# A change to a kernel

A Trainium2 kernel in Tile for eight cores. Each change is traced through the code before it is run; then its result is given, and at the end why.

## The inputs

From the reference program:

~~~python
D_MODEL = 1024
BATCH = 1
SEQ = 512
DEPTH = 1
MIX_WIDTH = 512
RG_BLOCKS = 8
RG_BLOCK = MIX_WIDTH // RG_BLOCKS
RG_C = 8.0
CONV_WIDTH = 4
SB_HEADS = 8
SB_HEAD_DIM = MIX_WIDTH // SB_HEADS
Q_BLOCK = 128
HG_HEADS = 4
HG_KEY_DIM = MIX_WIDTH // HG_HEADS
HG_VAL_DIM = MIX_WIDTH // HG_HEADS
HG_CHUNK = 64
D_FF = 4 * D_MODEL
N_BRANCH = 3
N_NORMS = 4
EPS = 1e-6
LB_FLOOR = 1e-30
IN_WIDTHS = (MIX_WIDTH,) * 8 + (D_MODEL,) * 3
D_IN = 8 * MIX_WIDTH + 3 * D_MODEL
kernel_name = "hybrid_rglru_stickbreak_hgrn2_trunk"
_drawn_inputs = setup_float32
def setup_float32(seed: int = 0) -> dict:
    key = jax.random.key(0)
    ks = jax.random.split(key, 20)
    f32 = jnp.float32
    nrm = lambda k, s: jax.random.normal(k, s, f32)
    x = nrm(ks[0], (BATCH, SEQ, D_MODEL))
    ln_gains = 1.0 + 0.02 * nrm(ks[1], (DEPTH, N_NORMS, D_MODEL))
    w_in = nrm(ks[2], (DEPTH, D_MODEL, D_IN)) * D_MODEL ** -0.5
    conv_w = nrm(ks[3], (DEPTH, CONV_WIDTH, MIX_WIDTH)) * CONV_WIDTH ** -0.5
    conv_b = 0.01 * nrm(ks[4], (DEPTH, MIX_WIDTH))
    rg_w_a = nrm(ks[5], (DEPTH, RG_BLOCKS, RG_BLOCK, RG_BLOCK)) * RG_BLOCK ** -0.5
    rg_b_a = 0.01 * nrm(ks[6], (DEPTH, MIX_WIDTH))
    rg_w_x = nrm(ks[7], (DEPTH, RG_BLOCKS, RG_BLOCK, RG_BLOCK)) * RG_BLOCK ** -0.5
    rg_b_x = 0.01 * nrm(ks[8], (DEPTH, MIX_WIDTH))
    u = jax.random.uniform(ks[9], (DEPTH, MIX_WIDTH), f32, minval=0.9, maxval=0.999)
    p = u ** (1.0 / RG_C)
    rg_lambda = jnp.log(p) - jnp.log1p(-p)
    lb_logits = 0.1 * nrm(ks[10], (DEPTH, MIX_WIDTH))
    hgrn_norm = 1.0 + 0.02 * nrm(ks[11], (DEPTH, HG_VAL_DIM))
    w_branch = nrm(ks[12], (DEPTH, N_BRANCH, MIX_WIDTH, D_MODEL)) * MIX_WIDTH ** -0.5
    w_out = nrm(ks[13], (DEPTH, D_MODEL, D_MODEL)) * D_MODEL ** -0.5
    w_up = nrm(ks[14], (DEPTH, D_MODEL, D_FF)) * D_MODEL ** -0.5
    w_down = nrm(ks[15], (DEPTH, D_FF, D_MODEL)) * D_FF ** -0.5
    return {"x": x, "ln_gains": ln_gains, "w_in": w_in, "conv_w": conv_w, "conv_b": conv_b,
            "rg_w_a": rg_w_a, "rg_b_a": rg_b_a, "rg_w_x": rg_w_x, "rg_b_x": rg_b_x,
            "rg_lambda": rg_lambda, "lb_logits": lb_logits, "hgrn_norm": hgrn_norm,
            "w_branch": w_branch, "w_out": w_out, "w_up": w_up, "w_down": w_down}
def setup_float32(seed=0):
    import zlib
    import numpy as np
    out = dict(_drawn_inputs(seed))
    spreads = {}
    factors = {}
    for name, (base, spread) in spreads.items():
        noise = np.random.default_rng([zlib.crc32(name.encode()), seed]).standard_normal(out[name].shape)
        drawn = base * np.exp(spread * noise) if base else spread * noise
        out[name] = __import__('jax').numpy.asarray(drawn.astype(out[name].dtype))
    for name, factor in factors.items():
        out[name] = (out[name] * factor).astype(out[name].dtype)
    return out
def setup_inputs():
    return {k: jnp.asarray(v).astype(jnp.bfloat16) for k, v in setup_float32(0).items()}
~~~

## The kernel

This version passes the check below. Lines that stand in the diff are not repeated here, as marked.

~~~python
import math
from concourse import mybir
import concourse.bass as bass
from concourse.masks import make_identity
bf = mybir.dt.bfloat16
f32 = mybir.dt.float32
AF = mybir.ActivationFunctionType
ALU = mybir.AluOpType
G8 = [list(range(8))]
ALLC = ("core_a", "core_b", "hbm")
def input_shard_spec():
    return {
        "w_up": (None, None, ALLC),
        "w_down": (None, ALLC, None),
        "conv_w": (None, None, ALLC),
        "conv_b": (None, ALLC),
        "rg_w_a": (None, ALLC, None, None),
        "rg_w_x": (None, ALLC, None, None),
        "rg_b_a": (None, ALLC),
        "rg_b_x": (None, ALLC),
        "rg_lambda": (None, ALLC),
        "hgrn_norm": (None, "hbm"),
    }
def kernel(tc, ins, outs):
    nc = tc.nc
    out = outs[0]
    ds = bass.ds
    V, S, P, T = nc.vector, nc.scalar, nc.gpsimd, nc.tensor
    x = ins["x"][0]
    w_in = ins["w_in"][0]
    with tc.sbuf_pool(name="sb", bufs=1) as sb, tc.psum_pool(name="ps", bufs=6) as pp, \
            tc.psum_pool(name="acc", bufs=1) as pa, \
            tc.manual_schedule(engines={mybir.EngineType.PE, mybir.EngineType.Activation, mybir.EngineType.Pool}):
        def ps(shape, dt=f32):
            return pp.tile(shape, dt, name="bank")
# ... lines 36 to 42 stand in the diff
        win = sb.tile([128, 8, 1024], bf, name="win", tag="big16")
        head = pid // 2
        def wload(eng, c0, n, off):
            eng.dma_start(out=win[:, :, c0:c0 + n],
                          in_=w_in[:, ds(off, n)].rearrange("(k p) n -> p k n", p=128))
        g0 = sb.tile([128, 8], bf, name="g0")
        cw = sb.tile([64, 4], bf, name="cw")
        cb = sb.tile([128, 1], bf, name="cb")
        bax = sb.tile([128, 1], bf, name="bax")
# ... lines 52 to 59 stand in the diff
        wload(nc.sync, 384, 64, pid * 64 + 512)
        wload(nc.sync, 448, 64, pid * 64 + 1024)
        wload(nc.sync, 512, 64, pid * 64)
        wload(nc.sync, 576, 64, pid * 64 + 3584)
        wload(nc.sync, 640, 384, pid * 384 + 4096)
        with nc.allow_non_contiguous_dma(reason="small per-channel vectors"):
            nc.sync.dma_start(out=cw[:], in_=ins["conv_w"][0].rearrange("k p -> p k"))
            for h in range(2):
                nc.sync.dma_start(out=cb[h * 64:(h + 1) * 64, :], in_=ins["conv_b"][0].rearrange("(p o) -> p o", o=1))
            nc.sync.dma_start(out=bax[0:64, :], in_=ins["rg_b_a"][0].rearrange("(p o) -> p o", o=1))
            nc.sync.dma_start(out=bax[64:128, :], in_=ins["rg_b_x"][0].rearrange("(p o) -> p o", o=1))
            nc.sync.dma_start(out=hgn[64:128, :], in_=ins["hgrn_norm"][0].rearrange("(p o) -> p o", o=1))
        nc.sync.dma_start(out=wax[:, 0:64], in_=ins["rg_w_a"][0, 0])
        nc.sync.dma_start(out=wax[:, 64:128], in_=ins["rg_w_x"][0, 0])
        wb = sb.tile([128, 3, 4, 1024], bf, name="wb", tag="big24")
        for br in range(3):
            nc.sync.dma_start(out=wb[:, br], in_=ins["w_branch"][0, br].rearrange("(j p) n -> p j n", p=128))
# ... lines 77 to 87 stand in the diff
        nc.sync.dma_start(out=wd[:], in_=ins["w_down"][0].rearrange("(k p) n -> p k n", p=128))
        zerom = sb.tile([128, 512], bf, name="zerom")
        V.memset(zerom[:], 0.0)
        nhalf = sb.tile([128, 1], f32, name="nhalf")
        P.memset(nhalf[:], -0.5)
        ident = sb.tile([128, 128], bf, name="ident")
        make_identity(nc, ident[:])
        negm = sb.tile([128, 128], bf, name="negm")
        P.affine_select(out=negm[:], in_=zerom[:, 0:128], pattern=[[-1, 128]], compare_op=ALU.is_gt, fill=-1e30,
                        base=0, channel_multiplier=1)
        onesm = sb.tile([128, 128], bf, name="onesm")
        V.memset(onesm[:], 1.0)
        masks = sb.tile([128, 6, 128], bf, name="masks")
        V.memset(masks[:, 1:6, :], 0.0)
        A3 = sb.tile([128, 4, 128], bf, name="A3")
        V.memset(A3[:], 0.0)
        epst = sb.tile([128, 1], f32, name="epst")
        V.memset(epst[:], 1e-6)
        warm = ps([128, 512])
        for _ in range(22):
            T.matmul(warm[:], zerom[:, 0:128], zerom[:], start=True, stop=True)
        dsg = sb.tile([128, 1], f32, name="dsg")
        S.activation(out=dsg[:], in_=zerom[:, 0:1], func=AF.Exp)
        g0f = sb.tile([128, 8], f32, name="g0f")
        V.tensor_copy(out=g0f[:], in_=g0[:])
        hT = sb.tile([128, 8, 512], bf, name="hT", tag="big8")
        fps = ps([128, 512])
        qps = ps([128, 512])
        vi = sb.tile([128, 4, 128], bf, name="vi")
        vps = ps([128, 4, 128])
        def stats(b):
            junk = sb.tile([128, 1024], bf, name="junk", bufs=2)
            ssq = sb.tile([128, 1], f32, name=f"ssq{b}")
            S.activation(out=junk[:], in_=xb[b][:], func=AF.Square, accum_out=ssq[:])
            ms = sb.tile([128, 1], f32, name=f"ms{b}")
            V.tensor_scalar(out=ms[:], in0=ssq[:], scalar1=1.0 / 1024, scalar2=1e-6, op0=ALU.mult, op1=ALU.add)
            inv = sb.tile([128, 1], f32, name=f"inv{b}")
            P.tensor_tensor(out=inv[:], in0=ms[:], in1=nhalf[:], op=ALU.pow)
            return inv
        invs = [stats(b) for b in range(4)]
        def norm_block(b):
            xs = sb.tile([128, 1024], bf, name="xs", bufs=2)
            V.tensor_scalar(out=xs[:], in0=xb[b][:], scalar1=invs[b][:], scalar2=None, op0=ALU.mult)
            tp = ps([128, 8, 128], bf)
            for k in range(8):
                T.transpose(tp[:, k, :], xs[:, k * 128:(k + 1) * 128], ident[:])
            if b == 1:
                for k in range(8):
                    S.activation(out=hT[:, k, b * 128:(b + 1) * 128], in_=tp[:, k, :], func=AF.Copy,
                                 scale=g0f[:, k:k + 1])
            else:
                V.tensor_tensor(out=hT[:, :, b * 128:(b + 1) * 128], in0=tp[:],
                                in1=g0f[:, :, None].to_broadcast([128, 8, 128]), op=ALU.mult)
        def fq(b, pst, c0):
            t = slice(b * 128, (b + 1) * 128)
            for k in range(8):
                T.matmul(pst[:, t], win[:, k, c0:c0 + 128], hT[:, k, t], start=(k == 0), stop=(k == 7))
        def vv(b):
            t = slice(b * 128, (b + 1) * 128)
            for k in range(8):
                T.matmul(vps[:, b, :], hT[:, k, t], win[:, k, 256:384], start=(k == 0), stop=(k == 7))
        def proj(c0):
            p_ = ps([128, 512])
            for k in range(8):
                T.matmul(p_[:], win[:, k, c0:c0 + 128], hT[:, k, :], start=(k == 0), stop=(k == 7))
            return p_
        norm_block(0)
        norm_block(1)
        fq(0, fps, 0)
        norm_block(2)
        fq(1, fps, 0)
        fq(0, qps, 128)
        norm_block(3)
        fq(1, qps, 128)
        fq(2, fps, 0)
        fq(2, qps, 128)
        vv(0)
        vv(1)
        fq(3, fps, 0)
        fq(3, qps, 128)
        vv(2)
        vv(3)
        lamf = sb.tile([64, 1], f32, name="lamf")
        V.tensor_copy(out=lamf[:], in_=lam[:])
        la = sb.tile([64, 1], f32, name="la")
        S.activation(out=la[:], in_=lamf[:], func=AF.Abs)
        S.activation(out=la[:], in_=la[:], func=AF.Exp, scale=-1.0)
        S.activation(out=la[:], in_=la[:], func=AF.Ln, bias=1.0)
        P.tensor_copy(out=masks[:, 0, :], in_=ident[:])
        for i in range(5):
            m = 1 << i
            v = masks[:, 1 + i, :].rearrange("p (n two m) -> p n two m", two=2, m=m)[:, :, 1, :]
            o = onesm[:].rearrange("p (n two m) -> p n two m", two=2, m=m)[:, :, 1, :]
            n = 128 // (2 * m)
            P.affine_select(out=v, in_=o, pattern=[[-2 * m, n], [0, m]], compare_op=ALU.is_ge, fill=0.0,
                            base=0, channel_multiplier=1)
            P.affine_select(out=v, in_=v, pattern=[[2 * m, n], [0, m]], compare_op=ALU.is_gt, fill=0.0,
                            base=m, channel_multiplier=-1)
        sf = sb.tile([128, 512], f32, name="sf")
        S.activation(out=sf[:], in_=fps[:], func=AF.Sigmoid)
        kk = sb.tile([128, 512], bf, name="kk")
        S.activation(out=kk[:], in_=fps[:], func=AF.Sigmoid, scale=-1.0)
        sq = sb.tile([128, 512], bf, name="sq")
        S.activation(out=sq[:], in_=qps[:], func=AF.Sigmoid)
        S.copy(out=vi[:], in_=vps[:])
        E = sb.tile([128, 512], f32, name="E1")
        V.tensor_scalar(out=E[:], in0=sf[:], scalar1=1e-30, scalar2=None, op0=ALU.add)
        qq = sb.tile([128, 512], bf, name="qq")
        V.tensor_tensor(out=qq[:], in0=qps[:], in1=sq[:], op=ALU.mult)
        Qr = sb.tile([128, 512], f32, name="Qr")
        V.tensor_tensor(out=Qr[:], in0=qq[:], in1=E[:], op=ALU.mult)
        Kr = sb.tile([128, 512], f32, name="Kr")
        P.tensor_copy(out=Kr[:], in_=kk[:])
        qkps = proj(384)
        rgps = proj(512)
        Lt = {}
        def level(m):
            nonlocal E
            L = sb.tile([128, 512], bf, name=f"L{m}")
            Lv = L[:].rearrange("p (n two m) -> p n two m", two=2, m=m)
            Qv = Qr[:].rearrange("p (n two m) -> p n two m", two=2, m=m)
            Kv = Kr[:].rearrange("p (n two m) -> p n two m", two=2, m=m)
            P.tensor_copy(out=Lv[:, :, 0, :], in_=Kv[:, :, 0, :])
            S.copy(out=Lv[:, :, 1, :], in_=Qv[:, :, 1, :])
            Lt[m] = L
            if m < 256:
                n = 512 // (2 * m)
                Ev = E[:].rearrange("p (n two) -> p n two", two=2)
                P.tensor_tensor(out=Kv[:, :, 0, :], in0=Kv[:, :, 0, :],
                                in1=Ev[:, :, 1:2].to_broadcast([128, n, m]), op=ALU.mult)
                V.tensor_tensor(out=Qv[:, :, 1, :], in0=Qv[:, :, 1, :],
                                in1=Ev[:, :, 0:1].to_broadcast([128, n, m]), op=ALU.mult)
# ... lines 220 to 242 stand in the diff
        for k in range(4):
            V.tensor_scalar(out=dg[:, k, :].rearrange("p (h f) -> p h f", h=2),
                            in0=ident[0:64, 0:64][:, None, :].to_broadcast([64, 2, 64]), scalar1=cwf[:, k:k + 1],
                            scalar2=None, op0=ALU.mult)
        cbf = sb.tile([128, 1], f32, name="cbf")
        V.tensor_copy(out=cbf[:], in_=cb[:])
        baxf = sb.tile([128, 1], f32, name="baxf")
        V.tensor_copy(out=baxf[:], in_=bax[:])
        lm = sb.tile([64, 1], f32, name="lm")
        V.tensor_scalar(out=lm[:], in0=lamf[:], scalar1=-1.0, scalar2=0.0, op0=ALU.mult, op1=ALU.max)
        chalf = sb.tile([64, 1], f32, name="chalf")
# ... lines 254 to 259 stand in the diff
            for tb, off in parts:
                n = 128 * (tb + 1)
                T.matmul(zp[:, off:off + n], qT[:, tb * 128:(tb + 1) * 128], kT[:, 0:n], start=True, stop=True,
# ... lines 263 to 314 stand in the diff
            T.matmul(ops[:, tblk * 128:(tblk + 1) * 128], vi[:, sblk, 64:128], A[:, col:col + 128],
                     start=False, stop=True, skip_group_check=True)
        def scores(lt, rt):
            sc = ps([128, 4, 128])
            for b in range(4):
                t = slice(b * 128, (b + 1) * 128)
                T.matmul(sc[:, b, :], lt[:, t], rt[:, t], start=True, stop=True)
            return sc
        def masked(i, sc):
            A = sb.tile([128, 512], bf, name="A", bufs=4)
            V.tensor_tensor(out=A[:].rearrange("p (b t) -> p b t", b=4), in0=sc[:],
                            in1=masks[:, i:i + 1, :].to_broadcast([128, 4, 128]), op=ALU.mult)
            return A
        def av4(A):
            for b in range(4):
# ... lines 330 to 343 stand in the diff
        order = [(3, s) for s in range(4)] + [(2, s) for s in range(3)] + [(0, 0)] + [(1, s) for s in range(2)]
        where = {p: i for i, p in enumerate(order)}
        for lo, hi in ((0, 8), (8, 10)):
            wtp = ps([128, hi - lo, 128], bf)
            for i in range(lo, hi):
# ... lines 349 to 514 stand in the diff
~~~

## The check

Each version is built for the chip and then run in the instruction-level simulator with its race detector on. The run must end, and the outputs must be finite and agree with the reference within bounds. A version can fail by a data race, a semaphore race, a deadlock, NaN or inf, wrong values, a read of memory that it has not written, or a refusal by the build. The simulator fills memory that was never written with NaN and refuses most reads of bytes that still belong to an earlier tile. Tile gives a tile its slot at its first write; tiles of one tag take their slots in the order in which the code first writes them, while other ready work may be reordered; a deadlock over slots is found when the kernel is built.

## Change 1, to the kernel above

~~~diff
--- before.py
+++ after.py
@@ -36,7 +36,7 @@
         xb = [sb.tile([128, 1024], bf, name=f"xin{b}") for b in range(4)]
         lam = sb.tile([64, 1], bf, name="lam")
         with nc.allow_non_contiguous_dma(reason="small per-channel vectors"):
-            nc.scalar.dma_start(out=lam[:], in_=ins["rg_lambda"][0].rearrange("(p o) -> p o", o=1))
+            nc.gpsimd.dma_start(out=lam[:], in_=ins["rg_lambda"][0].rearrange("(p o) -> p o", o=1))
         for b in range(4):
             nc.sync.dma_start(out=xb[b][:], in_=x[b * 128:(b + 1) * 128, :])
         pid = nc.partition_id()
@@ -52,8 +52,8 @@
         hgn = sb.tile([128, 1], bf, name="hgn")
         wax = sb.tile([64, 128], bf, name="wax")
         with nc.allow_non_contiguous_dma(reason="small per-channel vectors"):
-            nc.scalar.dma_start(out=g0[:], in_=ins["ln_gains"][0, 0].rearrange("(k p) -> p k", p=128))
-        wload(nc.scalar, 0, 128, head * 128 + 2560)
+            nc.gpsimd.dma_start(out=g0[:], in_=ins["ln_gains"][0, 0].rearrange("(k p) -> p k", p=128))
+        wload(nc.sync, 0, 128, head * 128 + 2560)
         wload(nc.sync, 128, 128, head * 128 + 2048)
         wload(nc.sync, 256, 64, pid * 64 + 1536)
         wload(nc.sync, 320, 64, pid * 64 + 3072)
@@ -77,11 +77,15 @@
         wo = sb.tile([128, 8, 1024], bf, name="wo")
         nc.sync.dma_start(out=wo[:], in_=ins["w_out"][0].rearrange("(k p) n -> p k n", p=128))
         xo = sb.tile([128, 512], bf, name="xo")
-        gb = sb.tile([128, 3, 512], bf, name="gb")
+        gb = sb.tile([128, 2, 512], bf, name="gb")
         for h in range(2):
             nc.sync.dma_start(out=xo[h * 64:(h + 1) * 64, :], in_=x[ds(pid * 64, 64), h * 512:(h + 1) * 512])
             nc.sync.dma_start(out=gb[h * 64:(h + 1) * 64],
-                              in_=ins["ln_gains"][0, 1:4, h * 512:(h + 1) * 512][None].to_broadcast([64, 3, 512]))
+                              in_=ins["ln_gains"][0, 1:3, h * 512:(h + 1) * 512][None].to_broadcast([64, 2, 512]))
+        g3 = sb.tile([128, 256], bf, name="g3")
+        for q in range(4):
+            nc.sync.dma_start(out=g3[q * 32:(q + 1) * 32],
+                              in_=ins["ln_gains"][0, 3:4, q * 256:(q + 1) * 256].to_broadcast([32, 256]))
         wu = sb.tile([128, 8, 512], bf, name="wu")
         nc.sync.dma_start(out=wu[:], in_=ins["w_up"][0].rearrange("(k p) n -> p k n", p=128))
         wd = sb.tile([128, 4, 1024], bf, name="wd")
@@ -220,23 +224,26 @@
                 E2 = sb.tile([128, n], f32, name=f"E{2 * m}")
                 V.tensor_tensor(out=E2[:], in0=Ev[:, :, 0], in1=Ev[:, :, 1], op=ALU.mult)
                 E = E2
-        y = sb.tile([64, 4, 512], bf, name="y")
+        yab = sb.tile([64, 2, 512], bf, name="yab")
+        yog = sb.tile([64, 2, 512], bf, name="yog")
         gt = sb.tile([128, 3, 512], bf, name="gt")
+        gr = sb.tile([128, 8, 3, 64], bf, name="gr")
+        yabr = sb.tile([64, 8, 2, 64], bf, name="yabr")
+        yogr = sb.tile([64, 8, 2, 64], bf, name="yogr")
+        coll = tc.collective(replica_groups=G8, shared_outs=[gr[:], yabr[:], yogr[:]], sems=3, stream="a")
+        cc = coll.__enter__()
+        def a2a(i, dst, src):
+            inc = cc.remote_dma_broadcast_einops(dst[:], src[:].rearrange("p c (s f) -> p c s f", s=8),
+                                                 remote_sem=cc.sems[i], rearrange="R p c S f -> S p R c f")
+            cc.wait_inc(cc.sems[i], inc, acquire=[dst[:]])
         qT = sb.tile([64, 512], bf, name="qT")
         kT = sb.tile([64, 512], bf, name="kT")
         S.activation(out=qT[:], in_=qkps[0:64, :], func=AF.Copy, scale=0.125)
+        level(1)
         S.copy(out=kT[:], in_=qkps[64:128, :])
-        level(1)
-        gp0 = proj(640)
-        xr = sb.tile([64, 515], bf, name="xr")
-        V.memset(xr[:, 0:3], 0.0)
-        S.copy(out=xr[:, 3:515], in_=rgps[0:64, :])
-        sg = sb.tile([128, 512], bf, name="sg")
-        S.activation(out=sg[64:128, :], in_=rgps[64:128, :], func=AF.Sigmoid)
-        hgnf = sb.tile([128, 1], f32, name="hgnf")
-        V.tensor_copy(out=hgnf[64:128, :], in_=hgn[64:128, :])
-        V.scalar_tensor_tensor(out=y[:, 3, :], in0=rgps[64:128, :], scalar=hgnf[64:128, :], in1=sg[64:128, :],
-                               op0=ALU.mult, op1=ALU.mult)
+        gsc = sb.tile([128, 1], f32, name="gsc")
+        V.memset(gsc[0:64, :], 1.0)
+        V.tensor_copy(out=gsc[64:128, :], in_=hgn[64:128, :])
         cwf = sb.tile([64, 4], f32, name="cwf")
         V.tensor_copy(out=cwf[:], in_=cw[:])
         dg = sb.tile([64, 4, 128], bf, name="dg")
@@ -254,6 +261,9 @@
         V.tensor_scalar(out=chalf[:], in0=lm[:], scalar1=la[:], scalar2=-4.0, op0=ALU.add, op1=ALU.mult)
         chunks = [(512, [(3, 0)]), (512, [(2, 0), (0, 384)]), (256, [(1, 0)])]
         wts = {}
+        prs = {tb: sb.tile([128, 128 * (tb + 1) + 1], bf, name=f"pr{tb}") for tb in range(4)}
+        for tb in range(4):
+            V.memset(prs[tb][:, 128 * (tb + 1):], 1.0)
         def attn_z(ci):
             w, parts = chunks[ci]
             zp = ps([128, w])
@@ -263,52 +273,62 @@
                          skip_group_check=True)
                 T.matmul(zp[:, off + n - 128:off + n], ident[:], negm[:], start=False, stop=True,
                          skip_group_check=True)
+            return zp
+        def attn_w(ci, zp):
+            w, parts = chunks[ci]
             keep = sb.tile([128, w], f32, name=f"keep{ci}", tag=f"keep{ci}")
             S.activation(out=keep[:], in_=zp[:], func=AF.Sigmoid, scale=-1.0)
             sz = sb.tile([128, w], bf, name=f"sz{ci}")
             S.activation(out=sz[:], in_=zp[:], func=AF.Sigmoid)
             for tb, off in parts:
                 n = 128 * (tb + 1)
-                pr = sb.tile([128, n + 1], bf, name=f"pr{tb}")
-                P.memset(pr[:, n:n + 1], 1.0)
                 kv = keep[:, off:off + n][:, ::-1]
-                V.tensor_tensor_scan(out=pr[:, 0:n][:, ::-1], data0=kv, data1=kv, initial=1.0,
+                V.tensor_tensor_scan(out=prs[tb][:, 0:n][:, ::-1], data0=kv, data1=kv, initial=1.0,
                                      op0=ALU.mult, op1=ALU.min)
                 wt = sb.tile([128, n], bf, name=f"wt{tb}")
-                V.tensor_tensor(out=wt[:], in0=sz[:, off:off + n], in1=pr[:, 1:n + 1], op=ALU.mult)
+                V.tensor_tensor(out=wt[:], in0=sz[:, off:off + n], in1=prs[tb][:, 1:n + 1], op=ALU.mult)
                 wts[tb] = wt
-        attn_z(0)
-        S.activation(out=gt[:, 0, :], in_=gp0[:], func=AF.Sigmoid)
+        z0 = attn_z(0)
+        z1 = attn_z(1)
+        z2 = attn_z(2)
         level(2)
+        xr = sb.tile([128, 515], bf, name="xr")
+        V.memset(xr[:, 0:3], 0.0)
+        S.activation(out=xr[:, 3:515], in_=rgps[:], func=AF.Copy, scale=gsc[:])
+        attn_w(0, z0)
+        level(4)
+        sg = sb.tile([128, 512], bf, name="sg")
+        S.activation(out=sg[64:128, :], in_=rgps[64:128, :], func=AF.Sigmoid)
+        attn_w(1, z1)
+        level(8)
+        attn_w(2, z2)
         cps = ps([128, 512])
         for k in range(4):
-            T.matmul(cps[:], dg[:, k, :], xr[:, k:k + 512], start=(k == 0), stop=(k == 3))
+            T.matmul(cps[:], dg[:, k, :], xr[0:64, k:k + 512], start=(k == 0), stop=(k == 3))
+        level(16)
         xc = sb.tile([128, 512], bf, name="xc")
         S.activation(out=xc[:], in_=cps[:], func=AF.Identity, bias=cbf[:])
-        attn_z(1)
-        gp1 = proj(768)
+        gp0 = proj(640)
         rps = ps([128, 512])
         T.matmul(rps[:], wax[:], xc[0:64, :], start=True, stop=True)
-        level(4)
+        level(32)
         ri = sb.tile([128, 512], f32, name="ri", tag="sf")
         S.activation(out=ri[:], in_=rps[:], func=AF.Sigmoid, bias=baxf[:])
         th = sb.tile([64, 512], f32, name="th")
         S.activation(out=th[:], in_=ri[0:64, :], func=AF.Tanh, scale=chalf[:])
-        attn_z(2)
         nth = sb.tile([64, 512], f32, name="nth")
         V.tensor_scalar(out=nth[:], in0=th[:], scalar1=-1.0, scalar2=0.0, op0=ALU.mult, op1=ALU.max)
-        rec = sb.tile([64, 512], f32, name="rec", tag="E1")
-        V.tensor_scalar(out=rec[:], in0=nth[:], scalar1=1.0, scalar2=None, op0=ALU.add)
-        V.reciprocal(out=rec[:], in_=rec[:])
+        den = sb.tile([64, 512], f32, name="den", tag="E1")
+        V.tensor_scalar(out=den[:], in0=nth[:], scalar1=1.0, scalar2=None, op0=ALU.add)
         a = sb.tile([64, 512], f32, name="a")
-        V.scalar_tensor_tensor(out=a[:], in0=th[:], scalar=1.0, in1=rec[:], op0=ALU.add, op1=ALU.mult)
+        V.scalar_tensor_tensor(out=a[:], in0=th[:], scalar=1.0, in1=den[:], op0=ALU.add, op1=ALU.divide)
+        level(64)
+        S.activation(out=gt[:, 0, :], in_=gp0[:], func=AF.Sigmoid)
+        level(128)
+        level(256)
         ix = sb.tile([64, 512], f32, name="ix")
         P.tensor_tensor(out=ix[:], in0=ri[64:128, :], in1=xc[64:128, :], op=ALU.mult)
-        ixr = sb.tile([64, 512], f32, name="ixr")
-        P.tensor_tensor(out=ixr[:], in0=ix[:], in1=rec[:], op=ALU.mult)
-        level(8)
-        S.activation(out=gt[:, 1, :], in_=gp1[:], func=AF.Sigmoid)
-        level(16)
+        P.tensor_tensor(out=yog[:, 1, :], in0=xr[64:128, 3:515], in1=sg[64:128, :], op=ALU.mult)
         ops = pa.tile([64, 512], f32, name="ops")
         T.matmul(ops[:], zerom[:, 0:64], zerom[:], start=True, stop=True, skip_group_check=True)
         def av(A, col, sblk, tblk):
@@ -330,14 +350,9 @@
                 av(A, b * 128, b, b)
         A0 = masked(0, scores(kk, qq))
         A1 = masked(1, scores(Lt[1], Lt[1]))
-        gp2 = proj(896)
-        S.activation(out=gt[:, 2, :], in_=gp2[:], func=AF.Sigmoid)
-        av4(A0)
-        av4(A1)
-        A0 = masked(2, scores(Lt[2], Lt[2]))
-        A1 = masked(3, scores(Lt[4], Lt[4]))
-        level(32)
-        level(64)
+        gp1 = proj(768)
+        S.activation(out=gt[:, 1, :], in_=gp1[:], func=AF.Sigmoid)
+        A2 = masked(2, scores(Lt[2], Lt[2]))
         av4(A0)
         av4(A1)
         wT = sb.tile([128, 10, 128], bf, name="wT")
@@ -349,166 +364,214 @@
                 tb, s_ = order[i]
                 T.transpose(wtp[:, i - lo, :], wts[tb][:, s_ * 128:(s_ + 1) * 128], ident[:])
             S.copy(out=wT[:, lo:hi, :], in_=wtp[:])
+        gp2 = proj(896)
+        S.activation(out=gt[:, 2, :], in_=gp2[:], func=AF.Sigmoid)
         sqn = sb.tile([64, 512], f32, name="sqn", tag="keep0")
         S.activation(out=sqn[:], in_=nth[:], func=AF.Sqrt)
         mu = sb.tile([64, 512], f32, name="mu", tag="keep1")
-        V.scalar_tensor_tensor(out=mu[:], in0=sqn[:], scalar=2.0, in1=ixr[:], op0=ALU.mult, op1=ALU.mult)
+        V.scalar_tensor_tensor(out=mu[:], in0=sqn[:], scalar=2.0, in1=den[:], op0=ALU.mult, op1=ALU.divide)
+        V.tensor_tensor(out=mu[:], in0=mu[:], in1=ix[:], op=ALU.mult)
         V.tensor_copy(out=mu[:, 0:1], in_=ix[:, 0:1])
-        V.tensor_tensor_scan(out=y[:, 0, :], data0=a[:], data1=mu[:], initial=0.0, op0=ALU.mult, op1=ALU.add)
-        A0 = masked(4, scores(Lt[8], Lt[8]))
-        A1 = masked(5, scores(Lt[16], Lt[16]))
-        level(128)
-        level(256)
+        V.tensor_tensor_scan(out=yab[:, 0, :], data0=a[:], data1=mu[:], initial=0.0, op0=ALU.mult, op1=ALU.add)
         ybp = pa.tile([64, 512], f32, name="ybp")
         for tb in range(4):
             for s_ in range(tb + 1):
                 T.matmul(ybp[:, tb * 128:(tb + 1) * 128], vi[:, s_, 0:64], wT[:, where[(tb, s_)], :],
                          start=(s_ == 0), stop=(s_ == tb))
-        S.copy(out=y[:, 1, :], in_=ybp[:])
-        av4(A0)
-        av4(A1)
+        S.copy(out=yab[:, 1, :], in_=ybp[:])
+        a2a(0, gr, gt)
+        a2a(1, yabr, yab)
+        A3m = masked(3, scores(Lt[4], Lt[4]))
+        av4(A2)
+        A4 = masked(4, scores(Lt[8], Lt[8]))
+        av4(A3m)
+        A5 = masked(5, scores(Lt[16], Lt[16]))
+        av4(A4)
         sc = scores(Lt[32], Lt[32])
         S.copy(out=A3[0:32, :, 32:64], in_=sc[0:32, :, 32:64])
         S.copy(out=A3[64:96, :, 96:128], in_=sc[64:96, :, 96:128])
         sc = scores(Lt[64], Lt[64])
         S.copy(out=A3[0:64, :, 64:128], in_=sc[0:64, :, 64:128])
+        av4(A5)
         sc = ps([128, 2, 128])
         for j in range(2):
             T.matmul(sc[:, j, :], Lt[128][:, 2 * j * 128:(2 * j + 1) * 128],
                      Lt[128][:, (2 * j + 1) * 128:(2 * j + 2) * 128], start=True, stop=True)
-        A0 = sb.tile([128, 512], bf, name="A", bufs=4)
-        S.copy(out=A0[:, 0:256], in_=sc[:].rearrange("p b t -> p (b t)"))
+        A6 = sb.tile([128, 512], bf, name="A", bufs=4)
+        S.copy(out=A6[:, 0:256], in_=sc[:].rearrange("p b t -> p (b t)"))
         sc = ps([128, 2, 256])
         for j in range(2):
             T.matmul(sc[:, j, :], Lt[256][:, j * 128:(j + 1) * 128], Lt[256][:, 256:512], start=True, stop=True)
-        A1 = sb.tile([128, 512], bf, name="A", bufs=4)
-        V.tensor_copy(out=A1[:], in_=sc[:].rearrange("p b t -> p (b t)"))
+        A7 = sb.tile([128, 512], bf, name="A", bufs=4)
+        S.copy(out=A7[:], in_=sc[:].rearrange("p b t -> p (b t)"))
         av4(A3[:].rearrange("p b t -> p (b t)"))
-        av(A0, 0, 0, 1)
-        av(A0, 128, 2, 3)
+        av(A6, 0, 0, 1)
+        av(A6, 128, 2, 3)
         for j in range(2):
             for tb in range(2):
-                av(A1, j * 256 + tb * 128, j, 2 + tb)
-        V.tensor_copy(out=y[:, 2, :], in_=ops[:])
-        gr = sb.tile([128, 8, 3, 64], bf, name="gr")
-        with tc.collective(replica_groups=G8, shared_outs=[gr[:]], sems=1, stream="a") as cc:
-            (rcv,) = cc.sems
-            inc = cc.remote_dma_broadcast_einops(gr[:], gt[:].rearrange("p c (s f) -> p c s f", s=8), remote_sem=rcv,
-                                                 rearrange="R p c S f -> S p R c f")
-            cc.wait_inc(rcv, inc, acquire=[gr[:]])
-        yr = sb.tile([64, 8, 4, 64], bf, name="yr")
-        with tc.collective(replica_groups=G8, shared_outs=[yr[:]], sems=1, stream="a") as cc:
-            (rcv,) = cc.sems
-            inc = cc.remote_dma_broadcast_einops(yr[:], y[:].rearrange("p c (s f) -> p c s f", s=8), remote_sem=rcv,
-                                                 rearrange="R p c S f -> S p R c f")
-            cc.wait_inc(rcv, inc, acquire=[yr[:]])
-        yK = sb.tile([128, 4, 4, 64], bf, name="yK")
-        yrv = yr[:].rearrange("p (j two) c f -> p j two c f", two=2)
-        V.tensor_copy(out=yK[0:64], in_=yrv[:, :, 0])
-        V.tensor_copy(out=yK[64:128], in_=yrv[:, :, 1])
-        osq = sb.tile([128, 4, 64], bf, name="osq")
-        V.tensor_tensor(out=osq[:], in0=yK[:, :, 2, :], in1=yK[:, :, 2, :], op=ALU.mult)
-        nps = ps([128, 256])
-        T.matmul(nps[:], onesm[:], osq[:].rearrange("p j f -> p (j f)"), start=True, stop=True)
-        rin = sb.tile([128, 256], f32, name="rin")
-        S.activation(out=rin[:], in_=nps[:], func=AF.Sqrt, scale=1.0 / 128, bias=epst[:])
-        V.reciprocal(out=rin[:], in_=rin[:])
-        og = sb.tile([128, 4, 64], f32, name="og")
-        V.tensor_tensor(out=og[:], in0=yK[:, :, 2, :], in1=yK[:, :, 3, :], op=ALU.mult)
-        yc = sb.tile([128, 4, 64], bf, name="yc")
-        V.tensor_tensor(out=yc[:], in0=og[:], in1=rin[:].rearrange("p (j f) -> p j f", j=4), op=ALU.mult)
+                av(A7, j * 256 + tb * 128, j, 2 + tb)
+        S.copy(out=yog[:, 0, 0:256], in_=ops[:, 0:256])
+        V.tensor_copy(out=yog[:, 0, 256:512], in_=ops[:, 256:512])
+        a2a(2, yogr, yog)
+        coll.__exit__(None, None, None)
         pair = sb.tile([128, 128], f32, name="pair")
         P.memset(pair[:], 0.0)
         for o in (0, 64, -64):
             P.affine_select(out=pair[:], in_=pair[:], pattern=[[-1, 128]], compare_op=ALU.not_equal, fill=1.0,
                             base=o, channel_multiplier=1)
+        quad = sb.tile([128, 128], f32, name="quad")
+        P.memset(quad[:], 0.0)
+        for o in (0, 32, -32, 64, -64, 96, -96):
+            P.affine_select(out=quad[:], in_=quad[:], pattern=[[-1, 128]], compare_op=ALU.not_equal, fill=1.0,
+                            base=o, channel_multiplier=1)
+        st = sb.tile([128, 4], f32, name="st")
+        jk = [sb.tile([128, 512], bf, name=f"jk{i}", tag="junk", bufs=2) for i in range(4)]
+        S.activation(out=jk[3][:], in_=xo[:], func=AF.Square, accum_out=st[:, 3:4])
+        yK = sb.tile([128, 2, 4, 64], bf, name="yK")
+        yK2 = sb.tile([128, 2, 4, 64], bf, name="yK2")
+        for r_, k_ in ((yabr, yK), (yogr, yK2)):
+            rv = r_[:].rearrange("p (j two) c f -> p two c j f", two=2)
+            V.tensor_copy(out=k_[0:64], in_=rv[:, 0])
+            V.tensor_copy(out=k_[64:128], in_=rv[:, 1])
         grv = gr[:].rearrange("p r c f -> p (r c) f")
         mg = sb.tile([128, 8, 64], f32, name="mg", tag="Qr")
         mT = sb.tile([128, 8, 64], bf, name="mT")
         tt = sb.tile([128, 8, 64], f32, name="tt", tag="Kr")
-        for br in range(3):
+        def branch(br, rhs):
             bp = ps([128, 8, 64])
             for c in range(8):
                 for j in range(4):
-                    rhs = yc[:, j, :] if br == 2 else yK[:, j, br, :]
-                    T.matmul(bp[:, c, :], wb[:, br, j, c * 128:(c + 1) * 128], rhs, start=(j == 0), stop=(j == 3))
-            gsl = grv[:, br * 8:(br + 1) * 8, :]
-            if br == 0:
-                V.tensor_tensor(out=mg[:], in0=bp[:], in1=gsl, op=ALU.mult)
-            else:
-                V.tensor_tensor(out=tt[:], in0=bp[:], in1=gsl, op=ALU.mult)
-                V.tensor_tensor(out=(mg if br == 1 else mT)[:], in0=mg[:], in1=tt[:], op=ALU.add)
+                    T.matmul(bp[:, c, :], wb[:, br, j, c * 128:(c + 1) * 128], rhs[:, j, :],
+                             start=(j == 0), stop=(j == 3))
+            return bp
+        bpa = branch(0, yK[:, 0])
+        V.tensor_tensor(out=mg[:], in0=bpa[:], in1=grv[:, 0:8, :], op=ALU.mult)
+        bpb = branch(1, yK[:, 1])
+        osq = sb.tile([128, 4, 64], bf, name="osq")
+        V.tensor_tensor(out=osq[:], in0=yK2[:, 0], in1=yK2[:, 0], op=ALU.mult)
+        nps = ps([128, 256])
+        T.matmul(nps[:], onesm[:], osq[:].rearrange("p j f -> p (j f)"), start=True, stop=True)
+        rin = sb.tile([128, 256], f32, name="rin")
+        S.activation(out=rin[:], in_=nps[:], func=AF.Sqrt, scale=1.0 / 128, bias=epst[:])
+        og = sb.tile([128, 4, 64], f32, name="og")
+        V.tensor_tensor(out=og[:], in0=yK2[:, 0], in1=yK2[:, 1], op=ALU.mult)
+        yc = sb.tile([128, 4, 64], bf, name="yc")
+        V.tensor_tensor(out=yc[:], in0=og[:], in1=rin[:].rearrange("p (j f) -> p j f", j=4), op=ALU.divide)
+        V.tensor_tensor(out=tt[:], in0=bpb[:], in1=grv[:, 8:16, :], op=ALU.mult)
+        P.tensor_tensor(out=mg[:], in0=mg[:], in1=tt[:], op=ALU.add)
+        bpc = branch(2, yc)
+        tt2 = sb.tile([128, 8, 64], f32, name="tt2", tag="sf")
+        for i in range(2):
+            cs = slice(i * 4, i * 4 + 4)
+            V.tensor_tensor(out=tt2[:, cs], in0=bpc[:, cs], in1=grv[:, 16 + i * 4:20 + i * 4, :], op=ALU.mult)
+            V.tensor_tensor(out=mT[:, cs], in0=mg[:, cs], in1=tt2[:, cs], op=ALU.add)
         op_ = ps([128, 512])
         for c in range(8):
             for h in range(2):
                 T.matmul(op_[h * 64:(h + 1) * 64, :], mT[:, c, :], wo[:, c, h * 512:(h + 1) * 512],
                          start=(c == 0), stop=(c == 7))
-        def rnorm(src, tag):
-            jk = sb.tile([128, 512], bf, name="jk")
-            s1 = sb.tile([128, 1], f32, name=f"s1{tag}")
-            S.activation(out=jk[:], in_=src, func=AF.Square, accum_out=s1[:])
-            p1 = ps([128, 1])
-            T.matmul(p1[:], pair[:], s1[:], start=True, stop=True)
-            r = sb.tile([128, 1], f32, name=f"r{tag}")
-            S.activation(out=r[:], in_=p1[:], func=AF.Sqrt, scale=1.0 / 1024, bias=epst[:])
-            V.reciprocal(out=r[:], in_=r[:])
-            return r
-        r1 = rnorm(op_[:], "a")
+        og1 = sb.tile([128, 512], f32, name="og1", tag="th")
+        V.tensor_tensor(out=og1[:], in0=op_[:], in1=gb[:, 0, :], op=ALU.mult)
+        S.activation(out=jk[0][:], in_=op_[:], func=AF.Square, accum_out=st[:, 0:1])
+        S.activation(out=jk[1][:], in_=og1[:], func=AF.Square, accum_out=st[:, 1:2])
+        V.scalar_tensor_tensor(out=jk[2][:], in0=og1[:], scalar=2.0, in1=xo[:], op0=ALU.mult, op1=ALU.mult,
+                               accum_out=st[:, 2:3])
+        stp = ps([128, 4])
+        T.matmul(stp[:], pair[:], st[:], start=True, stop=True)
+        r1 = sb.tile([128, 1], f32, name="r1")
+        S.activation(out=r1[:], in_=stp[:, 0:1], func=AF.Sqrt, scale=1.0 / 1024, bias=epst[:])
+        V.reciprocal(out=r1[:], in_=r1[:])
+        n2 = sb.tile([128, 1], f32, name="n2")
+        stc = sb.tile([128, 4], f32, name="stc")
+        V.tensor_copy(out=stc[:], in_=stp[:])
+        V.scalar_tensor_tensor(out=n2[:], in0=stc[:, 1:2], scalar=r1[:], in1=stc[:, 2:3], op0=ALU.mult, op1=ALU.add)
+        V.scalar_tensor_tensor(out=n2[:], in0=n2[:], scalar=r1[:], in1=stc[:, 3:4], op0=ALU.mult, op1=ALU.add)
+        r2 = sb.tile([128, 1], f32, name="r2")
+        V.tensor_scalar(out=n2[:], in0=n2[:], scalar1=0.0, scalar2=None, op0=ALU.max)
+        S.activation(out=r2[:], in_=n2[:], func=AF.Sqrt, scale=1.0 / 1024, bias=epst[:])
         x1 = sb.tile([128, 512], f32, name="x1")
-        V.scalar_tensor_tensor(out=x1[:], in0=op_[:], scalar=r1[:], in1=gb[:, 0, :], op0=ALU.mult, op1=ALU.mult)
-        V.tensor_tensor(out=x1[:], in0=x1[:], in1=xo[:], op=ALU.add)
-        r2 = rnorm(x1[:], "b")
+        V.scalar_tensor_tensor(out=x1[:], in0=og1[:], scalar=r1[:], in1=xo[:], op0=ALU.mult, op1=ALU.add)
+        V.reciprocal(out=r2[:], in_=r2[:])
         h2 = sb.tile([128, 512], bf, name="h2")
-        V.scalar_tensor_tensor(out=h2[:], in0=x1[:], scalar=r2[:], in1=gb[:, 1, :], op0=ALU.mult, op1=ALU.mult)
-        tp = ps([128, 4, 2, 64], bf)
+        h2T = [sb.tile([128, 2, 2, 64], bf, name=f"h2T{i}") for i in range(2)]
+        ha = [sb.tile([128, 8, 4, 64], bf, name=f"ha{i}") for i in range(2)]
+        with tc.collective(replica_groups=G8, shared_outs=[t_[:] for t_ in ha], sems=2, stream="b") as cc:
+            for i in range(2):
+                cs = slice(i * 256, (i + 1) * 256)
+                V.scalar_tensor_tensor(out=h2[:, cs], in0=x1[:, cs], scalar=r2[:], in1=gb[:, 1, cs], op0=ALU.mult,
+                                       op1=ALU.mult)
+                tp = ps([128, 2, 2, 64], bf)
+                for c in range(2):
+                    T.transpose(tp[:, c].rearrange("p h f -> p (h f)"),
+                                h2[:, (2 * i + c) * 128:(2 * i + c + 1) * 128], ident[:])
+                S.copy(out=h2T[i][:].rearrange("p h c f -> p c h f"), in_=tp[:])
+                inc = cc.remote_dma_broadcast_einops(ha[i][:], h2T[i][:].rearrange("p h c f -> p (h c) f"),
+                                                     remote_sem=cc.sems[i], repeat="R p k f -> S p R k f")
+                cc.wait_inc(cc.sems[i], inc, acquire=[ha[i][:]])
+        u = sb.tile([128, 4, 512], bf, name="u")
+        ups = [ps([128, 512]) for _ in range(4)]
+        for i in range(2):
+            for c in range(4):
+                for j in range(4):
+                    k = (j // 2) * 4 + 2 * i + j % 2
+                    T.matmul(ups[c][:].rearrange("p (r f) -> p r f", r=8), wu[:, k, c * 128:(c + 1) * 128],
+                             ha[i][:, :, j, :], start=(i == 0 and j == 0), stop=(i == 1 and j == 3))
         for c in range(4):
-            T.transpose(tp[:, c].rearrange("p h f -> p (h f)"), h2[:, c * 128:(c + 1) * 128], ident[:])
-        h2T = sb.tile([128, 2, 4, 64], bf, name="h2T")
-        V.tensor_copy(out=h2T[:].rearrange("p h c f -> p c h f"), in_=tp[:])
-        ha = sb.tile([128, 8, 8, 64], bf, name="ha")
-        with tc.collective(replica_groups=G8, shared_outs=[ha[:]], sems=1, stream="a") as cc:
-            (rcv,) = cc.sems
-            inc = cc.remote_dma_broadcast_einops(ha[:], h2T[:].rearrange("p h c f -> p (h c) f"), remote_sem=rcv,
-                                                 repeat="R p k f -> S p R k f")
-            cc.wait_inc(rcv, inc, acquire=[ha[:]])
-        u = sb.tile([128, 4, 512], bf, name="u")
-        for c in range(4):
-            up = ps([128, 512])
-            for k in range(8):
-                T.matmul(up[:].rearrange("p (r f) -> p r f", r=8), wu[:, k, c * 128:(c + 1) * 128], ha[:, :, k, :],
-                         start=(k == 0), stop=(k == 7))
             rl = sb.tile([128, 512], bf, name="rl", bufs=2)
-            S.activation(out=rl[:], in_=up[:], func=AF.Relu)
+            S.activation(out=rl[:], in_=ups[c][:], func=AF.Relu)
             V.tensor_tensor(out=u[:, c, :], in0=rl[:], in1=rl[:], op=ALU.mult)
-        dd = sb.tile([128, 8, 512], bf, name="dd", tag="big8")
-        for s in range(8):
-            dp = ps([128, 512])
-            for c in range(4):
-                for h in range(2):
-                    T.matmul(dp[h * 64:(h + 1) * 64, :], u[:, c, s * 64:(s + 1) * 64], wd[:, c, h * 512:(h + 1) * 512],
-                             start=(c == 0), stop=(c == 3))
-            if s % 2:
-                V.tensor_copy(out=dd[:, s, :], in_=dp[:])
-            else:
-                S.copy(out=dd[:, s, :], in_=dp[:])
-        dr = sb.tile([128, 8, 512], bf, name="dr", tag="big16")
-        with tc.collective(replica_groups=G8, shared_outs=[dr[:]], sems=1, stream="a") as cc:
-            (rcv,) = cc.sems
-            inc = cc.remote_dma_broadcast_einops(dr[:], dd[:], remote_sem=rcv, rearrange="R p S f -> S p R f")
-            cc.wait_inc(rcv, inc, acquire=[dr[:]])
-        mp = ps([128, 512])
-        for r in range(8):
-            T.matmul(mp[:], ident[:], dr[:, r, :], start=(r == 0), stop=(r == 7))
-        r3 = rnorm(mp[:], "c")
-        yo = sb.tile([128, 512], bf, name="yo")
-        yt = sb.tile([128, 512], f32, name="yt", tag="sf")
-        V.scalar_tensor_tensor(out=yt[:], in0=mp[:], scalar=r3[:], in1=gb[:, 2, :], op0=ALU.mult, op1=ALU.mult)
-        V.tensor_tensor(out=yo[:], in0=yt[:], in1=x1[:], op=ALU.add)
-        yall = sb.tile([128, 8, 512], bf, name="yall", tag="big24")
-        with tc.collective(replica_groups=G8, shared_outs=[yall[:]], sems=1, stream="a") as cc:
-            (rcv,) = cc.sems
-            inc = cc.remote_dma_broadcast_einops(yall[:], yo[:], remote_sem=rcv, repeat="R p f -> S p R f")
-            cc.wait_inc(rcv, inc, acquire=[yall[:]])
-        for h in range(2):
-            (nc.sync if h == 0 else nc.scalar).dma_start(
-                out=out[0].rearrange("(r f) (h c) -> h f r c", r=8, h=2)[h], in_=yall[h * 64:(h + 1) * 64])
+        x1q = [sb.tile([128, 256], f32, name=f"x1q{i}") for i in range(2)]
+        for hf in range(2):
+            for q in range(4):
+                P.tensor_copy(out=x1q[hf][q * 32:(q + 1) * 32, :],
+                              in_=x1[(q // 2) * 64 + hf * 32:(q // 2) * 64 + hf * 32 + 32,
+                                     (q % 2) * 256:(q % 2) * 256 + 256])
+        dd_ = sb.tile([128, 2, 8, 256], bf, name="dd", tag="big8")
+        dd = [dd_[:, i] for i in range(2)]
+        dr_ = sb.tile([128, 2, 8, 256], bf, name="dr", tag="big16")
+        dr = [dr_[:, i] for i in range(2)]
+        yo = [sb.tile([128, 256], bf, name=f"yo{i}") for i in range(2)]
+        yall_ = sb.tile([128, 2, 8, 256], bf, name="yall", tag="big24")
+        yall = [yall_[:, i] for i in range(2)]
+        with tc.collective(replica_groups=G8, shared_outs=[dr_[:], yall_[:]], sems=4, stream="c") as cc:
+            for hf in range(2):
+                for s2 in range(4):
+                    dp = ps([128, 2, 256])
+                    for si in range(2):
+                        s_ = s2 * 2 + si
+                        for c in range(4):
+                            for q in range(4):
+                                T.matmul(dp[q * 32:(q + 1) * 32, si, :],
+                                         u[:, c, s_ * 64 + hf * 32:s_ * 64 + hf * 32 + 32],
+                                         wd[:, c, q * 256:(q + 1) * 256], start=(c == 0), stop=(c == 3),
+                                         tile_position=(0, q * 32))
+                    if s2 % 2:
+                        V.tensor_copy(out=dd[hf][:, 2 * s2:2 * s2 + 2, :], in_=dp[:])
+                    else:
+                        S.copy(out=dd[hf][:, 2 * s2:2 * s2 + 2, :], in_=dp[:])
+                inc = cc.remote_dma_broadcast_einops(dr[hf], dd[hf], remote_sem=cc.sems[hf],
+                                                     rearrange="R p S f -> S p R f")
+                cc.wait_inc(cc.sems[hf], inc, acquire=[dr[hf]])
+            for hf in range(2):
+                mp = ps([128, 256])
+                for r in range(8):
+                    T.matmul(mp[:], ident[:], dr[hf][:, r, :], start=(r == 0), stop=(r == 7))
+                s3 = sb.tile([128, 1], f32, name=f"s3{hf}")
+                S.activation(out=jk[hf][:, 0:256], in_=mp[:], func=AF.Square, accum_out=s3[:])
+                yt = sb.tile([128, 256], f32, name=f"yt{hf}")
+                V.tensor_tensor(out=yt[:], in0=mp[:], in1=g3[:], op=ALU.mult)
+                p3 = ps([128, 1])
+                T.matmul(p3[:], quad[:], s3[:], start=True, stop=True)
+                r3 = sb.tile([128, 1], f32, name=f"r3{hf}")
+                S.activation(out=r3[:], in_=p3[:], func=AF.Sqrt, scale=1.0 / 1024, bias=epst[:])
+                V.reciprocal(out=r3[:], in_=r3[:])
+                V.scalar_tensor_tensor(out=yo[hf][:], in0=yt[:], scalar=r3[:], in1=x1q[hf][:], op0=ALU.mult,
+                                       op1=ALU.add)
+                inc = cc.remote_dma_broadcast_einops(yall[hf], yo[hf][:], remote_sem=cc.sems[2 + hf],
+                                                     repeat="R p f -> S p R f")
+                cc.wait_inc(cc.sems[2 + hf], inc, acquire=[yall[hf]])
+        for hf in range(2):
+            for q in range(4):
+                nc.sync.dma_start(
+                    out=out[0].rearrange("(r h f) (q c) -> h q f r c", r=8, h=2, q=4)[hf, q],
+                    in_=yall[hf][q * 32:(q + 1) * 32])
~~~

### Trace

1. The diff, in order.
- Loads: `lam` and `g0` move to the gpsimd queue; `wload(…, 0, 128, …)` moves to sync. `gb` shrinks to 2 gains and `g3` [128,256] is added with 4 DMAs.
- `y` splits into `yab` and `yog`. `gr`, `yabr`, `yogr` are declared early under one collective with 3 semaphores. `sg`, `hgnf` and the old `y[:, 3]` go; `gsc` comes.
- `attn_z` splits into `attn_z` and `attn_w`; the `prs` tiles get their ones column from Vector memsets.
- `xr` grows to 128 partitions; the levels are spread out; `rec` becomes `den` (tag `E1`) with divides.
- Score, `A` and av4 order changes; three `a2a` calls are added.
- `quad`, `st`, and `jk`, four tiles with `tag="junk", bufs=2`, are added; the branch merge is reworked, with `tt2` on tag `sf` and `og1` on tag `th`.
- The norm is done from `stp` [128,4]; `h2T`, `ha` are halved; `ups` holds four banks; the down projection has two halves with 4 semaphores; the output leaves in 8 DMAs.

2. Loads. `lam`, `g0` and the first `win` columns are written once, whole, before `lamf`, `g0f` and `fq` read them. The queue change alters only who issues; Tile tracks the dependency through the tile. `g3` rows q*32 to q*32+31 for q = 0..3 cover 128 partitions. `gb[:, 0]` and `gb[:, 1]` are ln_gains 1 and 2, and `g3` is gain 3, which matches the later uses. These close.

3. `xr`, `gsc`, `yog`. Is every byte of `xr` written? `V.memset(xr[:, 0:3], 0.0)` covers columns 0..2 on 128 partitions, and the activation covers 3..514 with `scale=gsc[:]`. `gsc[0:64]` is memset, `gsc[64:128]` copied from `hgn[64:128]`, which has its DMA. `yog[:, 1]` is the product of `xr[64:128, 3:515]` and `sg[64:128]`, both written above. Pool touches no PSUM here. This agrees with gate times gain times sigmoid.

4. PSUM slots of the six `bank` tiles around the attention. `qkps` and `rgps` are live, then `z0`, `z1`, `z2`: five. `qkps` is last read by the `kT` copy, before `attn_z(0)`. `cps` is the next request; `qkps` is released by then, so with `rgps` and `z0` to `z2` it makes five of the six. `ops` and `ybp` take the two banks of `acc`, 6 + 2 = 8 banks, which fits the 8 that the Trainium skill's PSUM page gives per partition.

5. `prs` tiles. Tile tb has 128(tb+1)+1 columns; the memset covers the last one and the scan the others. For tb = 3, columns 0..511 come from the scan and 512 from the memset; `prs[3][:, 1:513]` reads columns 1..512, all of them written. Closed.

6. Recurrence. `a` = (th+1)/(nth+1), and `mu` = 2·sqrt(nth)/den·ix, the same algebra as the former reciprocal form. `den` takes the `E1` slot, whose earlier tile is read last in `level(1)`, well before. Fine.

7. Tag `A`, bufs 4. First writes are A0, A1, A2, A3m, A4, A5, A6, A7. A4 needs A0's slot, whose `av4(A0)` precedes it on PE. A5 needs A1's, also used earlier. A6 needs A2's slot, read by `av4(A2)` earlier; A7 needs A3m's, likewise. No late reader stands behind a later writer here.

8. Tag `junk`. The lines are
`jk = [sb.tile([128, 512], bf, name=f"jk{i}", tag="junk", bufs=2) for i in range(4)]`.
The default-tagged `junk` tiles of `stats` share the tag: four first writes, each with one access, so all are released after the four Square activations. Then the first writes of the `jk` tiles in code order are:
 - `S.activation(out=jk[3][:], in_=xo[:], …)`: takes a slot, call it slot 0. No later access, so it is released after this instruction.
 - `S.activation(out=jk[0][:], in_=op_[:], …)`: slot 1.
 - `S.activation(out=jk[1][:], in_=og1[:], …)`: slot 0, after jk[3] is released.
 - `V.scalar_tensor_tensor(out=jk[2][:], …, accum_out=st[:, 2:3])`: needs a third live slot unless jk[0] or jk[1] is finished.

9. When do jk[0] and jk[1] finish? A release depends on all accessors of its tile. In the last loop stands `S.activation(out=jk[hf][:, 0:256], in_=mp[:], func=AF.Square, accum_out=s3[:])`, for hf = 0 and hf = 1. So jk[0] stays live until hf = 0 there, and jk[1] until hf = 1. Both slots are therefore held when jk[2] asks.

10. Can that late activation run before jk[2] has its slot? Trace back from hf = 0: `mp` reads `dr[0]`, received from `dd[0]`; `dd` comes from `u`, `u` from `ups`, `ups` from `ha`, `ha` from `h2T`, `h2` from `r2`, `r2` from `n2`, `n2` from `stc[:, 2:3]`, `stc` from `stp`, and `stp` is the matmul over all of `st[:]`, including column 2. Column 2 is written by the very instruction whose `out` is jk[2]. So jk[2]'s writer waits for the release of jk[0] or jk[1], and that release waits for jk[2]'s writer. For hf = 1 the chain through `dd[1]` and `u` is the same.

11. Could another assignment escape it? The tag has 2 slots, and 3 tiles must be live at once: jk[0], jk[1], jk[2]. Vector may be reordered, so jk[2] could be taken early; but its slot order follows the code's first writes, after jk[0] and jk[1]. Its input `og1` gives it no way round. The cycle does not depend on timing.

12. The rest, briefly. `tt2` on tag `sf` follows `ri`, last read by `ix`. `og1` on tag `th` follows `th`, last read by `a`. `stp` is copied to `stc` before the two-input Vector operations, so no Vector instruction takes two PSUM tensors. `ups` takes four banks, with `tp` already drained. Each `dp` row group q is in its own quadrant with `tile_position=(0, q * 32)`, matching the output partitions.

13. Weighing. Only step 10 leaves a fault, and it holds on every schedule: two `junk` slots against three tiles live together, with the release downstream of the blocked write. It should be met when the schedule is built, before any value is computed. The forecast is a deadlock over slots.

Verdict before the run: it deadlocks (chance of passing: 4 in 100).

### Result

The version deadlocked.

~~~text
concourse.bass_interp.DeadlockException: Deadlock detected!
Tile jk2_820 (needed by I-970, InstTensorScalarPtr from kernel.py::477) is waiting for a slot of tag 'junk' of pool 'sb' (bufs=2); all of that tag's slots are held by jk0_818, jk1_819.
If the tiles on a line above must be live at the same time, raise bufs= for their tag or give some of them another tag.
Core 0, ins I-972, InstMatmult from kernel.py::480 deadlocked waiting for instruction I-970, InstTensorScalarPtr from kernel.py::477 to complete in instruction I-972
Core 0, ins I-974, InstActivation from kernel.py::482 deadlocked waiting for instruction I-972, InstMatmult from kernel.py::480 to complete in instruction I-974
Core 0, ins I-975, InstReciprocal from kernel.py::483 deadlocked waiting for instruction I-974, InstActivation from kernel.py::482 to complete in instruction I-975
Core 0, ins I-978, InstTensorCopy from kernel.py::486 deadlocked waiting for instruction I-972, InstMatmult from kernel.py::480 to complete in instruction I-978
Core 0, ins I-978, InstTensorCopy from kernel.py::486 deadlocked waiting for instruction I-974, InstActivation from kernel.py::482 to complete in instruction I-978
Core 0, ins I-979, InstTensorScalarPtr from kernel.py::487 deadlocked waiting for instruction I-978, InstTensorCopy from kernel.py::486 to complete in instruction I-979
Core 0, ins I-979, InstTensorScalarPtr from kernel.py::487 deadlocked waiting for instruction I-975, InstReciprocal from kernel.py::483 to complete in instruction I-979
Core 0, ins I-980, InstTensorScalarPtr from kernel.py::488 deadlocked waiting for instruction I-978, InstTensorCopy from kernel.py::486 to complete in instruction I-980
Core 0, ins I-980, InstTensorScalarPtr from kernel.py::488 deadlocked waiting for instruction I-975, InstReciprocal from kernel.py::483 to complete in instruction I-980
Core 0, ins I-980, InstTensorScalarPtr from kernel.py::488
~~~

## Trying a fix

Steps 8 to 10 found this: `jk2_820`, needed by I-970, waits while `jk0_818` and `jk1_819` hold both `junk` slots until the last loop's `jk[hf]` writes. Those writes need their own scratch tiles, which ends the early lives without a third slot.

~~~diff
--- before.py
+++ after.py
@@ -558,5 +558,6 @@
                     T.matmul(mp[:], ident[:], dr[hf][:, r, :], start=(r == 0), stop=(r == 7))
                 s3 = sb.tile([128, 1], f32, name=f"s3{hf}")
-                S.activation(out=jk[hf][:, 0:256], in_=mp[:], func=AF.Square, accum_out=s3[:])
+                jm = sb.tile([128, 256], bf, name=f"jm{hf}", tag="junk", bufs=2)
+                S.activation(out=jm[:], in_=mp[:], func=AF.Square, accum_out=s3[:])
                 yt = sb.tile([128, 256], f32, name=f"yt{hf}")
                 V.tensor_tensor(out=yt[:], in0=mp[:], in1=g3[:], op=ALU.mult)
~~~

Each `jk` tile now has one access, so `jk[0]` is released after its Square and `jk[2]` can take that slot. The two `jm` tiles come later and are also accessed once. They are smaller than the slot, so SBUF does not grow. The first fault may have hidden another one in the halved collectives or the `divide` operations, but their slots, semaphores and layouts close on reading. A pass is likely. Chance of passing: 82 in 100.

The patched version stopped with an error in the simulator.

~~~text
concourse.bass_interp.WorkerFailure: Worker process crashed during simulation: 1 (exit code 1), 2 (exit code 1), 3 (exit code 1), 4 (exit code 1), 5 (exit code 1), 6 (exit code 1), 7 (exit code 1), 8 (exit code 1)
Worker 1 raised NotImplementedError: DVE TensorScalarPtr wait:S[DVE_88]>=64 out=[dt.float32@a_597_set:[[512, 64], [1, 512]]] in=[dt.float32@th_591_set:[[512, 64], [1, 512]], 1, dt.float32@den_595_set:[[512, 64], [1, 512]]] op0=AluOpType.add reverse0=False op1=AluOpType.divide reverse1=False apply_transpose=False is_tensor_scalar_addr=False is_scalar_tensor_tensor=True is_tensor_tensor_scan=False negate_second_output=False  update:S[DVE_88]++1 layer=timed_kernel: divide has no VectorE implementation on trn2 (neuron-cc rejects it); use GpSimd
(The other workers' errors are in this exception's `raised`, and on stderr.)
~~~

### A second try, on top of the first

The first fault is gone: no `junk` slot is reported now, and execution reaches an instruction error that it hid. Worker 1 stops at the DVE TensorScalarPtr with output `a_597` and inputs `th_591` and `den_595`, op0 add and op1 divide. VectorE has no `divide` on trn2. Change 1 set this off by replacing the reciprocal and product for `a` with `op1=ALU.divide`. The same slip stands at `mu`, also over `den`, and at `yc`, over `rin`. A repair must supply both quotients without Vector division. GpSimd is offered by the message, but `V.reciprocal` followed by `ALU.mult` is the form in the passing kernel and leaves Pool's order alone. `den` has no reader except `a` and `mu`, and `rin` none except `yc`, so both can be inverted in place.

~~~diff
--- before.py
+++ after.py
@@ -321,6 +321,7 @@
         den = sb.tile([64, 512], f32, name="den", tag="E1")
         V.tensor_scalar(out=den[:], in0=nth[:], scalar1=1.0, scalar2=None, op0=ALU.add)
+        V.reciprocal(out=den[:], in_=den[:])
         a = sb.tile([64, 512], f32, name="a")
-        V.scalar_tensor_tensor(out=a[:], in0=th[:], scalar=1.0, in1=den[:], op0=ALU.add, op1=ALU.divide)
+        V.scalar_tensor_tensor(out=a[:], in0=th[:], scalar=1.0, in1=den[:], op0=ALU.add, op1=ALU.mult)
         level(64)
         S.activation(out=gt[:, 0, :], in_=gp0[:], func=AF.Sigmoid)
@@ -370,5 +371,5 @@
         S.activation(out=sqn[:], in_=nth[:], func=AF.Sqrt)
         mu = sb.tile([64, 512], f32, name="mu", tag="keep1")
-        V.scalar_tensor_tensor(out=mu[:], in0=sqn[:], scalar=2.0, in1=den[:], op0=ALU.mult, op1=ALU.divide)
+        V.scalar_tensor_tensor(out=mu[:], in0=sqn[:], scalar=2.0, in1=den[:], op0=ALU.mult, op1=ALU.mult)
         V.tensor_tensor(out=mu[:], in0=mu[:], in1=ix[:], op=ALU.mult)
         V.tensor_copy(out=mu[:, 0:1], in_=ix[:, 0:1])
@@ -457,5 +458,6 @@
         V.tensor_tensor(out=og[:], in0=yK2[:, 0], in1=yK2[:, 1], op=ALU.mult)
         yc = sb.tile([128, 4, 64], bf, name="yc")
-        V.tensor_tensor(out=yc[:], in0=og[:], in1=rin[:].rearrange("p (j f) -> p j f", j=4), op=ALU.divide)
+        V.reciprocal(out=rin[:], in_=rin[:])
+        V.tensor_tensor(out=yc[:], in0=og[:], in1=rin[:].rearrange("p (j f) -> p j f", j=4), op=ALU.mult)
         V.tensor_tensor(out=tt[:], in0=bpb[:], in1=grv[:, 8:16, :], op=ALU.mult)
         P.tensor_tensor(out=mg[:], in0=mg[:], in1=tt[:], op=ALU.add)
~~~

All three printed Vector divisions become products with a reciprocal. `nth` is at least 0, so `den` is at least 1 before inversion, and `epst` keeps `rin` positive. Tile orders the in-place writes before their readers, and no tile or slot is added. The remaining risk lies in code the simulator had not yet reached, such as the accumulator output of `jk[2]`, the Pool partition copies and the half-sized collectives. Their layouts close on reading. Chance of passing: 80 in 100.

The patched version passed the check.

The pass confirms both patches together: the slot cycle and the Vector division are cured (the patched version was not run on a chip). It gives up the direct divide and brings back two `V.reciprocal` calls. By the message, GpSimd was the other place for the divisions. The second cause says "both quotients"; there are three, `a`, `mu` and `yc`. The first cause says "the last loop's"; the output loop follows it.

## Why change 1 failed

Tile releases a slot only after every access to its tile, and the release stage of the language states this. Before the change, `rnorm` made a fresh `jk` tile on each call, so no late write kept an early tile alive.

The second rule comes from the simulator's message: an operation in the `ALU` list need not exist on every engine. The starting kernel's printed lines kept to `V.reciprocal` and a product.

On a chip. The build stops while the instructions are being ordered, so no program exists and nothing reaches a chip.

The trace in hindsight. The forecast was right, by the real cause. Steps 8 to 10 decided it.

Step 1 is false in one item: "`sg`, `hgnf` and the old `y[:, 3]` go". `sg` stays; its tile and Sigmoid move below `attn_w(0, z0)`, as step 3 itself then uses it. Step 9 calls the loop with the late Square the last one; the loop of output DMAs follows it, which changes nothing in the cycle.

Step 6 ends "Fine." on the algebra and the slot of `den`, and step 13 says that only step 10 leaves a fault. The algebra and the slot hold, but both verdicts are wrong: the first try's run showed that `op1=ALU.divide` has no Vector implementation, a fault that the deadlock had hidden. No step asked whether the engine has the operation. The patched version's pass then bears out the rest of the change, as far as the check goes.

To carry over. When scratch tiles of one tag are made together and some are written again later, count how many are live at once against `bufs=`, and check whether the later access depends on a tile still waiting for a slot. When a change brings in a new operation such as `ALU.divide`, ask also whether its engine has it, because a deadlock can hide that fault.
